# A change to a kernel

A Trainium2 kernel in raw Bass. Each change is traced through the code before it is run; then its result is given, and at the end why.

## The inputs

From the reference program:

~~~python
D_MODEL = 1024
BATCH = 1
SEQ = 2048
DEPTH = 2
DEC_BATCH = 1
DEC_SEQ = 64
PAST_LEN = 1024
CHUNK = 64
Q_BLOCK = 128
EPS = 1e-6
ROPE_BASE = 10000.0
MLA_HEADS = 8
QK_NOPE = 64
QK_ROPE = 32
V_HEAD = 64
Q_LORA = 384
KV_LORA = 256
M_HEADS = 4
M_DK = 64
M_DV = 128
G_HEADS = 8
G_DK = 128
G_DV = 128
CONV_W = 4
MIX_A = MLA_HEADS * V_HEAD + M_HEADS * M_DV
MIX_C = G_HEADS * G_DV
G_CONV_CH = 2 * G_HEADS * G_DK + G_HEADS * G_DV
IN_A_SIZES = (Q_LORA, KV_LORA, QK_ROPE, M_HEADS * M_DK, M_HEADS * M_DK, M_HEADS * M_DV,
              M_HEADS, M_HEADS, M_HEADS * M_DV, MIX_A)
IN_C_SIZES = (G_CONV_CH, G_HEADS, G_HEADS, MIX_C)
IN_A_DIM = sum(IN_A_SIZES)
IN_C_DIM = sum(IN_C_SIZES)
kernel_name = 'hybrid_mla_mlstm_gdn_stream_step'
~~~

## The kernel

This version passes the check below. Parts that the changes do not touch are left out, as marked.

~~~python
from contextlib import ExitStack
import concourse.bass as bass
from concourse import mybir
F32 = mybir.dt.float32
ALU = mybir.AluOpType
ACT = mybir.ActivationFunctionType
AXX = mybir.AxisListType.X
P = 128
D = 1024
SEQ = 2048
DEC = 64
PAST = 1024
KD = D // P
# ... lines 14 to 18 left out
DQ = DN + DR
# ... lines 20 to 23 left out
C_Q, C_KV, C_MQ, C_MV, C_G, C_MO, C_Z, W_A = 0, 384, 672, 1184, 1696, 1704, 2216, 3240
W_C = GC + 2 * GH + GH * GD
# ... lines 26 to 31 left out
class Chain:
    def __init__(self, eng, sem, per_round=0):
        self.eng, self.sem, self.n, self.base, self.k = eng, sem, per_round, 0, 0
    def round(self, t):
        assert self.k in (0, self.n), (self.k, self.n)
        self.base, self.k = t * self.n, 0
    def link(self, ins):
        self.k += 1
        ins.then_inc(self.sem, 1)
        self.eng.wait_ge(self.sem, self.base + self.k)
def later(count):
    return not isinstance(count, int) or count > 0
def tile_rounds(eng, body):
    for t in range(2):
        body(t, t, 0, t + 1)
    with eng.Fori(1, NT // 2 - 1) as i:
        for u in range(2):
            body(i * 2 + u, u, i, i * 2 + u + 1)
# ... lines 50 to 108 stand in the diff
        def sb(name, shape):
            return ctx.enter_context(nc.sbuf_tensor(name, shape, F32))
# ... lines 111 to 117 stand in the diff
            ("consts_in", "vec_in", "bcast_in", "cols_done", "cols_out", "silu_t", "silu_done", "own", "zeroed"))
        block = ctx.enter_context(nc.Block())
        @block.sync
        def _(sp):
            sp.dma_start(K["cs"][:, :, :], io["cos_sin"].rearrange("p (t c) -> p t c", c=DR)).then_inc(consts_in, 16)
            sp.dma_start(K["consts"][:, :, :], io["consts"].rearrange("p (c n) -> p c n", n=P)).then_inc(consts_in, 16)
            at = 0
            for name, n in (("c_prompt", 8), ("c_sample", 8), ("a_b_ada", 24), ("a_g_norm", 8), ("a_g_q_a", 3),
                            ("c_b_ada", 24), ("c_g_norm", 8)):
                src = io[name]
                src = src.rearrange("a (r p) -> (a r) p", p=P) if len(src.shape) == 2 else \
                    src.rearrange("(r p) -> r p", p=P)
# ... lines 130 to 136 stand in the diff
                              ("g_gout", "c_g_out"), ("a_log", "c_a_log"),
                              ("dt_b", "c_dt_bias")):
                src = io[name]
                if len(src.shape) == 2:
                    src = src.rearrange("a b -> (a b)")
                act.dma_start(K[dst], src.partition_broadcast(P)).then_inc(bcast_in, 16)
            act.wait_ge(cols_out, 1)
            nc.scalar.activation(tc[:, :], K["cols"][:, 0:16], ACT.Tanh, scale=0.5).then_inc(silu_t, 1)
            act.wait_ge(bcast_in, 16 * 7)
            mod.store(act, sc["gate"])
        @block.tensor
        def _(pe):
            ident = K["consts"][:, 0, :]
            pe.wait_ge(consts_in, 32)
            pe.wait_ge(vec_in, 16 * 8)
# ... lines 152 to 158 stand in the diff
            dve.wait_ge(cols_done, 2)
            nc.vector.tensor_copy(K["cols"][:, :], ps_vec[:, 0:83]).then_inc(cols_out, 1)
            ch.link(nc.vector.tensor_copy(K["wconv"][:, :], ps_vec[:, 128:224]))
# ... lines 162 to 168 stand in the diff
            nc.gpsimd.memset(K["abb"][:, :, :], 0.0).then_inc(zeroed, 1)
            nc.gpsimd.memset(K["expo"][:, :], -0.5).then_inc(zeroed, 1)
            pool.wait_ge(zeroed, 3)
def load_wkv(sp, io, wk, wv, loaded):
    w = io["a_w_kv_b"]
    for k in range(2):
        for dst, c0 in ((wk, 0), (wv, DN)):
            sp.dma_start(dst[:, k, :].rearrange("p (h d) -> p h d", d=DN),
                         w[k * P:(k + 1) * P, :, c0:c0 + DN]).then_inc(loaded, 16)
def project_a(nc, io, sc, K):
    with ExitStack() as ctx:
        def sb(name, shape):
            return ctx.enter_context(nc.sbuf_tensor("a_" + name, shape, F32))
        def sem(name):
            return nc.alloc_semaphore("a_" + name)
        w_in = sb("w_in", [P, KD, W_A])
# ... lines 185 to 187 left out
        x = [sb(f"x{u}", [P, D]) for u in range(2)]
        xn = sb("xn", [P, D])
        hT = [sb(f"hT{u}", [P, KD, P]) for u in range(2)]
        junk = sb("junk", [P, D])
# ... lines 192 to 205 left out
        pst = [ctx.enter_context(nc.psum_tensor(f"a_pst{i}", [P, 4, P], F32)) for i in range(2)]
        psp = [ctx.enter_context(nc.psum_tensor(f"a_psp{i}", [P, 512], F32)) for i in range(2)]
        bank = [ctx.enter_context(nc.psum_tensor(f"a_bank{i}", [P, 512], F32)) for i in range(4)]
# ... lines 209 to 227 left out
        block = ctx.enter_context(nc.Block())
        @block.sync
        def _(sp):
            names = list(PARTS)
            for name, (c0, c1) in PARTS.items():
# ... lines 233 to 237 left out
                sp.dma_start(w_in[:, :, c0:c1], io["a_w_in"][:, c0:c1].rearrange("(k p) n -> p k n", p=P)).then_inc(part_in[name], 16)
            def store(t, u, i, nxt):
                n = rows(t)
                sp.wait_ge(lat_scaled, t + 1)
                out = io["p_kv"][bass.ds(t * P, P), :] if n == P else io["s_kv"]
                sp.dma_start(out, ckr[:n, 0:KVL]).then_inc(st_c, 16)
                b, c = slot("mv", t)
                sp.wait_ge(freed[b], c)
                sp.dma_start(sc["ym"][bass.ds(t * P, n), 0:S_G], ym[:n, :]).then_inc(st_y, 16)
                b, c = slot("v", t)
                sp.wait_ge(freed[b], c)
                sp.wait_ge(roped, t + 1)
                out = io["p_kr"][bass.ds(t * P, P), :] if n == P else io["s_kr"]
                sp.dma_start(out, qf[:n, H, DN:]).then_inc(st_r, 16)
                sp.dma_start(sc["v"][bass.ds(t * P, n), :], v[:n, :]).then_inc(st_v, 16)
                sp.wait_ge(gates_out, t + 1)
                sp.dma_start(sc["ym"][bass.ds(t * P, n), S_G:S_W], gt[:n, :]).then_inc(st_g, 16)
            tile_rounds(sp, store)
# ... lines 256 to 279 left out
        def _(pe):
            def turn_x(t):
                n = rows(t)
                pe.wait_ge(x_scaled, t + 1)
                for k in range(KD):
# ... lines 285 to 292 left out
            def proj(t, u, name, c0, w):
                n = rows(t)
                o, done = claim(name, t)
                for k in range(KD):
                    mm = nc.tensor.matmul(o[:n, 0:w], hT[u][:, k, :n], w_in[:, k, c0:c0 + w],
                                          start=(k == 0), stop=(k == KD - 1))
# ... lines 299 to 357 left out
        def _(act):
            ch = Chain(act, act_own, 1)
            def square_x(t, u, i):
                n = rows(t)
                act.wait_ge(x_in[u], 16 * (i + 1))
                nc.scalar.activation(junk[:n, :], x[u][:n, :], ACT.Square, scale=float(D) ** -0.5,
                                     accum_out=xs[:n, 0:1]).then_inc(x_squared, 1)
                act.wait_ge(x_squared, t + 1)
            def turned_x(t, u):
                n = rows(t)
                s = PROMPT if n == P else SAMPLE
                for k in range(KD):
                    if k % 4 == 0:
                        act.wait_ge(xT_done, 2 * t + 1 + k // 4)
                    ins = nc.scalar.activation(hT[u][:, k, :n], pst[k // 4][:, k % 4, :n], ACT.Identity,
                                               bias=K["shift"][:, 0, k, s:s + 1], scale=K["scale"][:, 0, k, s:s + 1])
# ... lines 374 to 381 left out
            def body(t, u, i, nxt):
                n = rows(t)
                ch.round(t)
                if nxt is not None:
                    square_x(nxt, 1 - u, i + u)
                for name, src, width, col in (("qa", qa, QL, 0), ("ckr", ckr, KVL, 1)):
                    b, c = slot(name, t)
                    act.wait_ge(freed[b], c)
                    ins = nc.scalar.activation(junk[:n, 0:width], src[:n, 0:width], ACT.Square,
                                               scale=float(width) ** -0.5, accum_out=ls[:n, col:col + 1])
# ... lines 392 to 406 left out
                nc.scalar.activation(tz[:n, 0, :], o[:n, :], ACT.Tanh, scale=0.5).then_inc(free, 1)
                o, free = take("z0", t)
                nc.scalar.activation(tz[:n, 1, :], o[:n, :], ACT.Tanh, scale=0.5).then_inc(z_tanh, 1)
                for half in range(2):
                    o, free = take(f"q{half}", t)
                    nc.scalar.activation(qf[:n, half * 4:half * 4 + 4, :],
                                         o[:n, 0:384].rearrange("p (h d) -> p h d", d=DQ), ACT.Copy,
                                         scale=float(DQ) ** -0.5).then_inc(free, 1)
# ... lines 415 to 419 left out
                nc.scalar.activation(tz[:n, 2, :], o[:n, :], ACT.Tanh, scale=0.5).then_inc(z_tanh, 1)
# ... lines 421 to 434 left out
        def _(dve):
            ch = Chain(dve, dve_own, 14)
            def scale_x(t, u):
                n = rows(t)
                dve.wait_ge(x_squared, t + 1)
                nc.vector.tensor_scalar(xs[:n, 1:2], xs[:n, 0:1], EPS, None, ALU.add).then_inc(x_mean, 1)
# ... lines 441 to 449 left out
            def body(t, u, i, nxt):
                n = rows(t)
                ch.round(t)
# ... lines 453 to 461 left out
                nc.vector.tensor_scalar(ls[:n, 2:4], ls[:n, 0:2], EPS, None, ALU.add).then_inc(lat_mean, 1)
# ... lines 463 to 467 left out
                nc.vector.tensor_tensor(K["mif"][:n, bass.ds(t, 1), :].rearrange("p a g -> p (a g)"),
                                        o[:n, 0:8], K["b_if"][:n, :], ALU.add).then_inc(free, 1)
# ... lines 470 to 480 left out
                ch.link(nc.vector.tensor_scalar(tz[:n, 0:2, :], tz[:n, 0:2, :], 1.0, 0.5, ALU.add, ALU.mult))
# ... lines 482 to 500 left out
                nc.vector.tensor_tensor(x2, rt[:n, 2], rt[:n, 3], ALU.add).then_inc(roped, 1)
# ... lines 502 to 508 left out
                ch.link(nc.vector.tensor_scalar(tz[:n, 2, :], tz[:n, 2, :], 1.0, 0.5, ALU.add, ALU.mult))
# ... lines 510 to 518 left out
def project_past(nc, io, sc, K):
    with ExitStack() as ctx:
        def sb(name, shape):
            return ctx.enter_context(nc.sbuf_tensor("b_" + name, shape, F32))
        def sem(name):
            return nc.alloc_semaphore("b_" + name)
        wk = sb("wk", [P, 2, H * DN])
        wv = sb("wv", [P, 2, H * DV])
        c = sb("c", [P, NP, KVL])
        kr = sb("kr", [P, NP, DR])
# ... lines 529 to 535 stand in the diff
                             "st_v", "st_k", "own"))
        ident = K["consts"][:, 0, :]
        block = ctx.enter_context(nc.Block())
        @block.sync
        def _(sp):
            load_wkv(sp, io, wk, wv, w_in)
            sp.dma_start(c[:, :, :], io["cache_kv_latent"].rearrange("(t p) c -> p t c", p=P)).then_inc(c_in, 16)
            sp.dma_start(kr[:, :, :], io["cache_k_rope"].rearrange("(t p) c -> p t c", p=P)).then_inc(c_in, 16)
# ... lines 544 to 551 left out
        def _(pe):
            pe.wait_ge(w_in, 64)
            pe.wait_ge(c_in, 32)
            for t in range(NP):
# ... lines 556 to 561 left out
                nc.tensor.transpose(psr[:DR, 0:P], kr[:, t, :], ident).then_inc(turned, 1)
                pe.wait_ge(turned_out, t + 1)
                for k in range(2):
                    mm = nc.tensor.matmul(psv[:, :], cT[:, k, :], wv[:, k, :], start=(k == 0), stop=(k == 1))
                mm.then_inc(v_done, 1)
                for hp in range(4):
                    for k in range(2):
# ... lines 569 to 584 stand in the diff
            for t in range(NP):
                ch.round(t)
                dve.wait_ge(turned, t + 1)
                nc.vector.tensor_copy(cT[:, :, :], pst[:, 0:256].rearrange("p (k n) -> p k n", n=P)).then_inc(turned_out, 1)
                cols = slice(t * P, (t + 1) * P)
                ch.link(nc.vector.tensor_copy(kT[DN:DQ, :, cols], psr[:DR, 0:P].unsqueeze(1).broadcast_to([DR, H, P])))
                dve.wait_ge(k_done, t + 1)
# ... lines 592 to 598 stand in the diff
            return ctx.enter_context(nc.sbuf_tensor("c_" + name, shape, F32))
        def sem(name):
            return nc.alloc_semaphore("c_" + name)
        HALF = 8
        kT = sb("kT", [DQ, H, SEQ + DEC])
        v = sb("v", [P, NT + 1, H * DV])
        q = [sb(f"q{u}", [DQ, H, P]) for u in range(2)]
# ... lines 606 to 614 left out
        ps = ctx.enter_context(nc.psum_tensor("c_ps", [P, SEQ], F32))
        pst = [ctx.enter_context(nc.psum_tensor(f"c_pst{i}", [P, 4, P], F32)) for i in range(2)]
        pso = [ctx.enter_context(nc.psum_tensor(f"c_pso{i}", [P, 4, P], F32)) for i in range(2)]
# ... lines 618 to 625 left out
        turned = sem("turned")
# ... lines 627 to 666 left out
        block = ctx.enter_context(nc.Block())
# ... lines 668 to 716 left out
        def _(pe):
            def scores(s):
# ... lines 719 to 726 left out
                for i in range(pieces[t]):
# ... lines 728 to 730 left out
                    for a in range(c0, c1, 512):
                        b = min(a + 512, c1)
                        o = place[s, i] * HALF * P + a - c0
                        mm = nc.tensor.matmul(ps[:n, o:o + b - a], q[k % 2][:, h, :n],
                                              kT[:, h, col0[t] + a:col0[t] + b], start=True, stop=True)
                    mm.then_inc(scored, 1)
            def turn(s, g):
# ... lines 738 to 746 left out
                mm.then_inc(turned, 1)
# ... lines 748 to 795 left out
        def copy_turned(eng, copy, s, g):
# ... lines 797 to 799 left out
            eng.wait_ge(turned, c)
# ... lines 801 to 806 left out
        def _(act):
            def copy(out, src):
                return nc.scalar.activation(out, src, ACT.Copy)
            for s in STEPS:
                mine = copies(s - 1, 1) if 1 <= s <= N else []
                for i in range(2):
                    if i < len(mine):
                        copy_turned(act, copy, s - 1, mine[i])
                    if s < N and i < pieces[head(s)[0]]:
                        t, h = head(s)
                        n = rows(t)
                        if i == 0:
                            act.wait_ge(row_max, s + 1)
                            if s >= 2:
                                act.wait_ge(turned, last_group(s - 2))
                        c0, c1 = i * HALF * P, min((i + 1) * HALF * P, keys[t])
                        o = place[s, i] * HALF * P
                        nc.scalar.activation(prob[s % 2][:n, c0:c1], ps[:n, o:o + c1 - c0], ACT.Exp,
# ... lines 825 to 834 left out
        def _(dve):
            ch = Chain(dve, den_own)
            for s in STEPS:
                if s < N:
                    t, h = head(s)
                    n = rows(t)
                    for i in range(pieces[t]):
# ... lines 842 to 844 left out
                        if t != TS and i == pieces[t] - 1:
                            d = o + c1 - c0 - P
                            nc.vector.tensor_tensor(ps[:, d:d + P], ps[:, d:d + P], diag, ALU.add).then_inc(masked, 1)
                            dve.wait_ge(masked, mask_no[s])
                        if pieces[t] == 1:
                            nc.vector.tensor_reduce(negmax[:n, s % 2:s % 2 + 1], ps[:n, o:o + c1 - c0], AXX, ALU.max,
                                                    negate=True).then_inc(row_max, 1)
                        else:
                            nc.vector.tensor_reduce(part[:n, s % 2, i:i + 1], ps[:n, o:o + c1 - c0], AXX,
# ... lines 854 to 862 left out
                if s >= 12 and s == H * k + 12:
                    t, u = order[k], k % 2
                    n = rows(t)
                    if pieces[t] == 2:
                        ch.link(nc.vector.tensor_tensor(sums[u][:n, :, 0], sums[u][:n, :, 0], sums[u][:n, :, 1],
                                                        ALU.add))
# ... lines 869 to 877 left out
def mlstm(nc, io, sc, K):
    with ExitStack() as ctx:
        def sb(name, shape):
            return ctx.enter_context(nc.sbuf_tensor("m_" + name, shape, F32))
        def sem(name):
            return nc.alloc_semaphore("m_" + name)
        w_out = sb("w_out", [P, KD, D])
        gate = sb("gate", [P, 2, D])
# ... lines 886 to 888 left out
        mix = [sb(f"mix{u}", [P, D]) for u in range(2)]
        x = [sb(f"x{u}", [P, D]) for u in range(2)]
        xo = sb("xo", [P, D])
# ... lines 892 to 914 left out
        mixT = sb("mixT", [P, KD, P])
        bank = [ctx.enter_context(nc.psum_tensor(f"m_bank{i}", [P, 512], F32)) for i in range(8)]
        filled = [sem(f"filled{b}") for b in range(8)]
        freed = [sem(f"freed{b}") for b in range(8)]
        w_in, init_in, init_set, init_own, g_cut, m_ready, e_ready, qw_ready, kw_ready = (
            sem(n) for n in ("w_in", "init_in", "init_set", "init_own", "g_cut", "m_ready", "e_ready", "qw_ready",
# ... lines 921 to 926 left out
        ident, upto, after, negm, ones = (K["consts"][:, j, :] for j in (0, 1, 2, 4, 6))
        eye4 = K["consts"][0:MH, 0, 0:MH]
        def at(name, t):
            last = isinstance(t, int) and t == TS
            first = isinstance(t, int) and t == 0
            return {"qk": (0, 2 * t + 1), "numA": (0, 2 * t + 2), "numB": (1, 2 * t + 1), "mixT0": (1, 2 * t + 2),
                    "CA": (2, t + 1), "CB": (3, t + 1),
                    "gT": (4, 1 if first else 3 * t), "D": (4, 2 if first else 3 * t + 1),
# ... lines 935 to 943 left out
        def take(eng, name, t):
            b, c = at(name, t)
            eng.wait_ge(filled[b], c)
            return bank[b], freed[b]
        def used(eng, name, t):
            b, c = at(name, t)
            eng.wait_ge(freed[b], c)
        def by_head(ap, n, width=P):
            return ap.rearrange("p (h n) -> p h n", n=width)[:, :, :n]
        block = ctx.enter_context(nc.Block())
        @block.sync
        def _(sp):
            sp.dma_start(w_out[:, :, :], io["a_w_out"].rearrange("(k p) n -> p k n", p=P)).then_inc(w_in, 16)
            for s in range(2):
                sp.dma_start(gate[:, s, :], sc["gate"][s, 0, :].partition_broadcast(P)).then_inc(w_in, 16)
# ... lines 959 to 991 left out
            with nc.allow_non_contiguous_dma(reason="normalisers and maxima, 512 values"):
                for s, pre in enumerate("ps"):
                    sp.dma_start(io[pre + "_C"].rearrange("h k v -> k h v"), C[s][:, :, 0:MV]).then_inc(out_stored, 16)
                    sp.dma_start(io[pre + "_n"].rearrange("h k -> k h").unsqueeze(2), C[s][:, :, MV:]).then_inc(out_stored, 16)
                    last = mrow[1][:, P - 1:P] if s == PROMPT else mrow[0][:, DEC - 1:DEC]
                    sp.dma_start(io[pre + "_m"].rearrange("a h -> h a"), last).then_inc(out_stored, 16)
# ... lines 998 to 1019 left out
        def _(pe):
# ... lines 1021 to 1045 left out
            def project(t, half):
# ... lines 1047 to 1050 left out
                for k in range(KD):
                    mm = nc.tensor.matmul(o[:n, :], mixT[:, k, :n], w_out[:, k, half * 512:(half + 1) * 512],
                                          start=(k == 0), stop=(k == KD - 1))
# ... lines 1054 to 1057 left out
            def body(t, u, i, nxt):
# ... lines 1059 to 1061 left out
                o, done = claim(pe, "D", t)
# ... lines 1063 to 1082 left out
                if isinstance(t, int) and t == 1:
                    pe.wait_ge(w_in, 48)
# ... lines 1085 to 1128 left out
        def _(act):
            act.wait_ge(lf_e, 1)
            nc.scalar.activation(lt[:, :, :], lt[:, :, :], ACT.Exp, scale=-1.0).then_inc(lf_l, 1)
            act.wait_ge(lf_l, 1)
            nc.scalar.activation(lt[:, :, :], lt[:, :, :], ACT.Ln, bias=1.0).then_inc(lf_l, 1)
            def split_heads(dst, o, n, free, scale=1.0):
                nc.scalar.activation(dst[:, 0:MH:2, :n], by_head(o[0:MK, 0:2 * P], n), ACT.Copy, scale=scale)
                nc.scalar.activation(dst[:, 1:MH:2, :n], by_head(o[MK:P, 0:2 * P], n), ACT.Copy,
                                     scale=scale).then_inc(free, 1)
            def copies(t, u):
                n = rows(t)
                for name, dst, scale in (("qT", qT, 1.0), ("kT", kT, MK ** -0.5)):
                    o, free = take(act, name, t)
                    split_heads(dst, o, n, free, scale)
# ... lines 1143 to 1148 left out
            def body(t, u, i, nxt):
# ... lines 1150 to 1154 left out
                used(act, "D", t)
# ... lines 1156 to 1165 left out
        def _(dve):
            ch = Chain(dve, init_own)
# ... lines 1168 to 1175 left out
            prep = Chain(dve, lf_ready, 4)
            own = Chain(dve, dve_own, 10)
# ... lines 1178 to 1181 left out
            def maxima(t, u):
                n = rows(t)
                prep.round(t)
# ... lines 1185 to 1190 left out
                prep.link(nc.vector.tensor_tensor_scan(mrow[u][:, :n], grow[:, 1, :n], grow[:, 0, :n], prev,
                                                       ALU.add, ALU.max))
# ... lines 1193 to 1198 left out
            def residual(t, u, half):
# ... lines 1200 to 1205 left out
                nc.vector.tensor_tensor(xo[:n, c], o[:n, :], gate[:n, s, c], ALU.mult).then_inc(free, 1)
                used(dve, f"y{half}", t)
                ins = nc.vector.tensor_tensor(xo[:n, c], xo[:n, c], x[u][:n, c], ALU.add)
                if half == 0:
                    own.link(ins)
# ... lines 1211 to 1215 left out
            def body(t, u, i, nxt):
# ... lines 1217 to 1219 left out
                own.round(t)
                o, free = take(dve, "D", t)
                nc.vector.tensor_tensor(e[:n, :, :n], by_head(o[:n, :], n),
                                        negm[:n, :n].unsqueeze(1).broadcast_to([n, MH, n]), ALU.add).then_inc(free, 1)
# ... lines 1224 to 1237 left out
                if isinstance(t, int) and t == 1:
                    dve.wait_ge(w_in, 48)
                if first:
                    own.link(nc.vector.tensor_copy(dn[:, 0:1], negm[:, 0:1]))
# ... lines 1242 to 1245 left out
                for half in range(2):
                    o = num[half][0][:n, 0:2 * (MV + 1)].rearrange("p (h v) -> p h v", v=MV + 1)
                    own.link(nc.vector.tensor_copy(dn[:n, 2 * half:2 * half + 2], o[:, :, MV]))
                own.link(nc.vector.scalar_tensor_tensor(dn[:n, 0:4], dn[:n, 0:4], -1.0, dn[:n, 0:4], ALU.mult, ALU.max))
                own.link(nc.vector.tensor_tensor(dn[:n, 0:4], dn[:n, 0:4], ex[u][:n, 12:16], ALU.max))
                own.link(nc.vector.reciprocal(dn[:n, 4:8], dn[:n, 0:4]))
# ... lines 1252 to 1257 left out
                own.link(nc.vector.tensor_tensor(hq[:n, :, :], hm[:n, :, :], hm[:n, :, :], ALU.mult))
                own.link(nc.vector.tensor_reduce(ms[:n, 0:4], hq[:n, :, :], AXX, ALU.add))
                nc.vector.tensor_scalar(ms[:n, 4:8], ms[:n, 0:4], 1.0 / MV, EPS, ALU.mult, ALU.add).then_inc(h_mean, 1)
                dve.wait_ge(h_rstd, t + 1)
                own.link(nc.vector.tensor_tensor(hm[:n, :, :], hm[:n, :, :],
# ... lines 1263 to 1267 left out
                own.link(nc.vector.tensor_tensor(C[s][:, :, :], C[s][:, :, :],
                                                 ex[u][0:MK, 8:12].unsqueeze(2).broadcast_to([MK, MH, MV + 1]), ALU.mult))
                nc.vector.tensor_tensor(C[s][:, 0:2, :], C[s][:, 0:2, :],
                                        oA[0:MK, 0:2 * (MV + 1)].rearrange("p (h v) -> p h v", v=MV + 1), ALU.add).then_inc(freeA, 1)
                oB, freeB = take(dve, "CB", t)
                nc.vector.tensor_tensor(C[s][:, 2:4, :], C[s][:, 2:4, :],
                                        oB[0:MK, 0:2 * (MV + 1)].rearrange("p (h v) -> p h v", v=MV + 1), ALU.add).then_inc(freeB, 1)
            tile_rounds(dve, body)
            own.round(NT + 1)
            residual(TS, 0, 0)
            residual(TS, 0, 1)
def project_c(nc, io, sc, K):
    with ExitStack() as ctx:
        def sb(name, shape):
            return ctx.enter_context(nc.sbuf_tensor("d_" + name, shape, F32))
        def sem(name):
            return nc.alloc_semaphore("d_" + name)
        NB = GC // P
        W = 4 * P
        w_in = sb("w_in", [P, KD, W_C])
        x = sb("x", [P, D])
        xn = sb("xn", [P, D])
        xs = sb("xs", [P, 3])
        junk = sb("junk", [P, P])
        hT = [sb(f"hT{u}", [P, KD, W]) for u in range(2)]
# ... lines 1293 to 1302 left out
        pst = [ctx.enter_context(nc.psum_tensor(f"d_pst{i}", [P, 4, P], F32)) for i in range(2)]
        bank = [ctx.enter_context(nc.psum_tensor(f"d_bank{i}", [P, 512], F32)) for i in range(3)]
        tok = [ctx.enter_context(nc.psum_tensor(f"d_tok{i}", [P, 4, P], F32)) for i in range(2)]
        psc = ctx.enter_context(nc.psum_tensor("d_psc", [P, 512], F32))
        filled = [sem(f"filled{b}") for b in range(3)]
        freed = [sem(f"freed{b}") for b in range(3)]
        turned = [sem(f"turned{b}") for b in range(2)]
# ... lines 1310 to 1313 left out
        (headed, tailed, convolved, tanhed, silu_done, squared, q_mean, q_rstd, z_tanh, own, act_own) = (
            sem(n) for n in ("headed", "tailed", "convolved", "tanhed", "silu_done", "squared", "q_mean", "q_rstd",
                             "z_tanh", "own", "act_own"))
# ... lines 1317 to 1322 left out
        w_sem = [sem(f"w_in{j}") for j in range(len(parts))]
        ROUNDS = [[TS]] + [list(range(r, r + 4)) for r in range(0, NT, 4)]
        xtiles = [t for r in ROUNDS for t in r]
        class Item:
            def __init__(self, kind, r, a=0, b=0):
                self.kind, self.r, self.a, self.b = kind, r, a, b
                self.n = DEC if r == 0 else P
                self.tiles = len(ROUNDS[r]) if r is not None else 0
                self.w = self.n * self.tiles
# ... lines 1332 to 1382 left out
        block = ctx.enter_context(nc.Block())
        @block.sync
        def _(sp):
            sp.dma_start(prow[:, :], io["state_gdn_conv"].rearrange("j (b p) -> (j b) p", p=P)).then_inc(past_in, 16)
            for j, (c0, c1) in enumerate(parts):
                if j >= 2:
                    sp.wait_ge(w_sem[j - 2], 16)
                sp.dma_start(w_in[:, :, c0:c1], io["c_w_in"][:, c0:c1].rearrange("(k p) n -> p k n", p=P)).then_inc(w_sem[j], 16)
            for w in work:
                if w.kind == "z":
                    row = ROUNDS[w.r][w.a] * P
                    sp.wait_ge(freed[w.bank], w.held)
                    sp.dma_start(sc["z"][row:row + w.n, w.b * 512:(w.b + 1) * 512], zo[:w.n, :]).then_inc(st_z, 16)
# ... lines 1396 to 1440 left out
        def _(pe):
            pe.wait_ge(past_in, 16)
            nc.tensor.transpose(psc[:, 0:3 * NB], prow[:, :], ident[0:3 * NB, 0:3 * NB]).then_inc(pastT, 1)
            for w in work:
# ... lines 1445 to 1451 left out
                if w.kind == "x":
                    pe.wait_ge(x_scaled, w.k + 1)
                    for k in range(KD):
# ... lines 1455 to 1459 left out
                elif w.kind == "block":
                    if w.a == 0:
                        pe.wait_ge(hT_done, 2 * rounds_x[w.r])
                    for k in range(KD):
                        mm = nc.tensor.matmul(o[:, 0:w.w], w_in[:, k, w.a * P:(w.a + 1) * P], hT[w.r % 2][:, k, 0:w.w],
                                              start=(k == 0), stop=(k == KD - 1))
                    mm.then_inc(filled[w.bank], 1)
                elif w.kind in ("z", "ab"):
                    c0, width = (GC + 16 + w.b * 512, 512) if w.kind == "z" else (GC, 16)
                    for k in range(KD):
                        mm = nc.tensor.matmul(o[:n, 0:width], hT[w.r % 2][:, k, w.a * P:w.a * P + n],
                                              w_in[:, k, c0:c0 + width], start=(k == 0), stop=(k == KD - 1))
                    mm.then_inc(filled[w.bank], 1)
                elif w.kind == "turn":
# ... lines 1474 to 1479 left out
                    mm.then_inc(turned[u], 1)
# ... lines 1481 to 1487 left out
        def _(act):
            ch = Chain(act, act_own)
            tails = 0
            for w in work:
                n = w.n
                if w.kind == "norm":
# ... lines 1494 to 1496 left out
                    nc.scalar.activation(xn[:n, :], x[:n, :], ACT.Square, scale=float(D) ** -0.5,
                                         accum_out=xs[:n, 0:1]).then_inc(x_squared, 1)
                    act.wait_ge(x_squared, w.k + 1)
                elif w.kind == "x":
                    s = SAMPLE if w.r == 0 else PROMPT
                    for k in range(KD):
                        if k % 4 == 0:
                            act.wait_ge(xT_done, 2 * w.k + 1 + k // 4)
                        ins = nc.scalar.activation(hT[w.r % 2][:, k, w.a * P:w.a * P + n], pst[k // 4][:, k % 4, :n],
                                                   ACT.Identity, bias=K["shift"][:, 1, k, s:s + 1],
                                                   scale=K["scale"][:, 1, k, s:s + 1])
# ... lines 1508 to 1520 left out
                elif w.kind == "z":
# ... lines 1522 to 1525 left out
                    nc.scalar.activation(tz[:n, :], bank[w.bank][:n, :], ACT.Tanh, scale=0.5).then_inc(z_tanh, 1)
                elif w.kind == "turn":
                    u = w.k % 2
                    act.wait_ge(turned[u], w.k // 2 + 1)
# ... lines 1530 to 1554 left out
        def _(dve):
            ch = Chain(dve, own)
# ... lines 1557 to 1560 left out
            for w in work:
                n = w.n
                if w.kind == "norm":
                    dve.wait_ge(x_squared, w.k + 1)
                    nc.vector.tensor_scalar(xs[:n, 1:2], xs[:n, 0:1], EPS, None, ALU.add).then_inc(x_mean, 1)
# ... lines 1566 to 1569 left out
                elif w.kind == "block":
# ... lines 1571 to 1577 left out
                    for j in range(1, CW):
                        ins = nc.vector.scalar_tensor_tensor(cv[:, 0:w.w], xb[u][:, j:j + w.w], tap[j],
                                                             cv[:, 0:w.w], ALU.mult, ALU.add)
# ... lines 1581 to 1584 left out
                    if w.k >= 2:
                        dve.wait_ge(turned[u], w.k // 2)
                    nc.vector.scalar_tensor_tensor(sl[u][:, 0:w.w], th[:, 0:w.w], 1.0, cv[:, 0:w.w],
                                                   ALU.add, ALU.mult).then_inc(silu_done, 1)
                elif w.kind == "turn" and w.a < 2 * GH:
                    u, m = w.k % 2, w.tiles
                    dve.wait_ge(squared, w.q + 1)
                    nc.vector.tensor_scalar(ss[:n, 4:4 + m], ss[:n, 0:m], EPS, float(GD) if w.a < GH else 1.0,
                                            ALU.add, ALU.mult).then_inc(q_mean, 1)
# ... lines 1594 to 1609 left out
def deltanet(nc, io, sc, K):
    with ExitStack() as ctx:
        def sb(name, shape):
            return ctx.enter_context(nc.sbuf_tensor("g_" + name, shape, F32))
        def sem(name):
            return nc.alloc_semaphore("g_" + name)
        w_out = sb("w_out", [P, KD, D])
        gate = sb("gate", [P, 2, D])
# ... lines 1618 to 1640 left out
        (w_in, state_in, state_set, out_stored, own, par_d, par_a) = (
            sem(n) for n in ("w_in", "state_in", "state_set", "out_stored", "own", "par_d", "par_a"))
# ... lines 1643 to 1672 left out
        def take(eng, name, t):
            b, c = at(name, t)
            eng.wait_ge(filled[b], c)
            return bank[b], freed[b]
        def used(eng, name, t):
            b, c = at(name, t)
            eng.wait_ge(freed[b], c)
# ... lines 1680 to 1683 left out
        def state_is(eng, t, c):
            if isinstance(t, int) and t == TS:
                eng.wait_ge(state_in, 16)
            elif isinstance(t, int) and t == 0:
                eng.wait_ge(state_set, 1)
# ... lines 1689 to 1692 left out
        def _(sp):
# ... lines 1694 to 1703 left out
            sp.dma_start(w_out[:, :, :], io["c_w_out"].rearrange("(k p) n -> p k n", p=P)).then_inc(w_in, 16)
            for s in range(2):
                sp.dma_start(gate[:, s, :], sc["gate"][s, 1, :].partition_broadcast(P)).then_inc(w_in, 16)
            sp.dma_start(g_fin[:, :], io["g_final"].partition_broadcast(P)).then_inc(w_in, 16)
# ... lines 1708 to 1725 left out
            for s, pre in enumerate("ps"):
                for c in GR:
                    used(sp, f"dS{c}", NT - 1 if s == PROMPT else TS)
                sp.dma_start(io[pre + "_S"].rearrange("h k v -> k h v"), S[s][:, :, :]).then_inc(out_stored, 16)
# ... lines 1730 to 1734 left out
        def _(pe):
# ... lines 1736 to 1753 left out
            def body(t, u, i, nxt):
# ... lines 1755 to 1779 left out
                    nc.tensor.matmul(view(o, n, n), const["after"][:n, :n], gm[:n, heads(c), :n],
                                     start=True, stop=True).then_inc(done, 1)
# ... lines 1782 to 1793 left out
                if isinstance(t, int) and t == 1:
                    pe.wait_ge(w_in, 64)
# ... lines 1796 to 1838 left out
        def _(act):
            nc.scalar.activation(ea[:, :], K["a_log"], ACT.Exp).then_inc(par_a, 1)
            act.wait_ge(par_d, 1)
            nc.scalar.activation(soft[:, :, :], soft[:, :, :], ACT.Exp, scale=-1.0).then_inc(par_a, 1)
            act.wait_ge(par_a, 2)
            nc.scalar.activation(soft[:, :, :], soft[:, :, :], ACT.Ln, bias=1.0).then_inc(par_a, 1)
            nc.scalar.activation(bt[:, :, :], K["abb"][:, :, GH:], ACT.Tanh, scale=0.5).then_inc(par_a, 1)
# ... lines 1846 to 1952 left out
        def _(dve):
# ... lines 1954 to 1962 left out
            nc.vector.tensor_scalar(bt[:, :, :], bt[:, :, :], 1.0, 0.5, ALU.add, ALU.mult).then_inc(par_d, 1)
# ... lines 1964 to 1966 left out
            def add_y(t, u, half):
# ... lines 1968 to 1973 left out
                nc.vector.tensor_tensor(yo[:n, w], o[:n, :], gate[:n, s, w], ALU.mult).then_inc(free, 1)
                used(dve, f"y{half}", t)
                nc.vector.tensor_tensor(x[u][:n, w], x[u][:n, w], yo[:n, w], ALU.add).then_inc(x2_ready, 1)
            def final(t, u):
                n = rows(t)
                dve.wait_ge(x2_squared, t + 1)
                nc.vector.tensor_scalar(fs[:n, 1:2], fs[:n, 0:1], EPS, None, ALU.add).then_inc(x2_mean, 1)
# ... lines 1981 to 1983 left out
            def body(t, u, i, nxt):
# ... lines 1985 to 1988 left out
                for c in GR:
# ... lines 1990 to 1996 left out
                    nc.vector.tensor_tensor(TT[:n, heads(c), :n], TT[:n, heads(c), :n],
                                            eye[:n, :, :n].broadcast_to([n, 4, n]), ALU.add).then_inc(t0_ready, 1)
# ... lines 1999 to 2006 left out
                if isinstance(t, int) and t == 1:
                    dve.wait_ge(w_in, 64)
                if not first:
                    add_y(t - 1, 1 - u, 0)
                for k in range(LL):
# ... lines 2012 to 2015 left out
                    for c in GR:
                        o, free = take(dve, f"X{k}{c}", t)
                        nc.vector.tensor_tensor(Y[:n, heads(c), :n], view(o, n, n), eye[:n, :, :n].broadcast_to([n, 4, n]),
                                                ALU.add).then_inc(free, 1)
# ... lines 2020 to 2031 left out
                for c in GR:
                    o, free = take(dve, f"dS{c}", t)
                    dve.wait_ge(sd_ready, 2 * t + c + 1)
                    nc.vector.tensor_tensor(S[s][:, heads(c), :], Sd[:, heads(c), :], view(o, P, P), ALU.add).then_inc(free, 1)
                    o, free = take(dve, f"AU{c}", t)
                    used(dve, f"QS{c}", t)
                    nc.vector.tensor_tensor(o_sb[:n, heads(c), :], o_sb[:n, heads(c), :], view(o, n, P), ALU.add).then_inc(free, 1)
# ... lines 2039 to 2044 left out
                nc.vector.tensor_scalar(ms[:n, GH:2 * GH], ms[:n, 0:GH], 1.0 / GD, EPS, ALU.mult, ALU.add).then_inc(o_mean, 1)
# ... lines 2046 to 2067 left out
        io[name] = io[name][0]
# ... lines 2069 to 2072 left out
        sc = {"ym": scratch("ym", (T, S_W)), "v": scratch("v", (T, H * DV)), "kT": scratch("kT", (DQ, H, T)),
              "qT": scratch("qT", (DQ, H, T)), "pv": scratch("pv", (PAST, H * DV)),
              "pkT": scratch("pkT", (DQ, H, PAST)), "x1": scratch("x1", (T, D)),
              "mix": scratch("mix", (T, D)), "qkv": scratch("qkv", (T, GC)), "z": scratch("z", (T, D)), "gate": scratch("gate", (2, 2, D))}
        K = {}
# ... lines 2078 to 2110 left out
    arrays, io = {}, {}
# ... lines 2112 to 2115 left out
        io[name] = nc.dram_tensor(f"in_{name}", a.shape, mybir.dt.from_np(a.dtype), kind="ExternalInput").ap()
    for name, shape in OUTPUTS:
        io[name] = nc.dram_tensor(f"out_{name}", shape, F32, kind="ExternalOutput").ap()
# ... lines 2119 to 2121 left out
~~~

## The check

Each version is built for the chip and then run in the instruction-level simulator with its race detector on. The run must end, and the outputs must be finite and agree with the reference within bounds. A version can fail by a data race, a semaphore race, a deadlock, NaN or inf, wrong values, a read of memory that it has not written, or a refusal by the build. The simulator fills memory that was never written with NaN and refuses most reads of bytes that still belong to an earlier tile. The race detector takes semaphore waits and drains, with what follows from them, as order. Queue order serves between TensorE's matmuls and transposes, except in the row-tile case below; on another engine it does not order a compute instruction's write after an earlier compute instruction's read, whatever the distance. It also counts as data races, when nothing orders them, two engines on one PSUM bank and 32-partition quadrant, reads included; two matmuls from different row tiles of one tiling mode into one bank and quadrant; and two Pool instructions in which different Q7 cores both read or both write the same 16 partitions, the cores being counted from each operand's start partition. A wait on an engine's compute instruction covers its earlier compute instructions. Most reads of SBUF or PSUM bytes last written under another tensor's name are refused, padding included.

## Change 1, to the kernel above

~~~diff
--- before.py
+++ after.py
@@ -50,59 +50,66 @@
     for t in range(NT - 2, NT + 1):
         body(t, t % 2, t // 2, t + 1 if t < TS else None)
 class Modulation:
-    def __init__(self, nc, ctx, K, pre, layer):
-        self.nc, self.K, self.layer = nc, K, layer
-        self.w = [ctx.enter_context(nc.sbuf_tensor(f"{pre}wada{j}", [P, KD, D], F32)) for j in range(3)]
-        self.row = ctx.enter_context(nc.sbuf_tensor(pre + "mod_row", [2, 2 * D], F32))
-        self.gate = ctx.enter_context(nc.sbuf_tensor(pre + "mod_gate", [2, D], F32))
-        self.mt = ctx.enter_context(nc.sbuf_tensor(pre + "mt", [P, 16, 2], F32))
-        self.ps = ctx.enter_context(nc.psum_tensor(pre + "ps_mod", [P, 512], F32))
-        self.ps_row = [ctx.enter_context(nc.psum_tensor(f"{pre}ps_row{i}", [P, 512], F32)) for i in range(3)]
-        self.w_in = [nc.alloc_semaphore(f"{pre}wada_in{j}") for j in range(3)]
-        self.bias_in, self.row_done, self.row_out, self.turned, self.own, self.gate_stored = (
-            nc.alloc_semaphore(pre + n) for n in ("bias_in", "row_done", "row_out", "mod_turned", "mod_own", "gate_stored"))
-    def load(self, sp, w, b):
-        sp.dma_start(self.gate[:, :], b[2 * D:3 * D].partition_broadcast(2)).then_inc(self.bias_in, 16)
+    def __init__(self, nc, ctx, K):
+        self.nc, self.K = nc, K
+        self.w = [ctx.enter_context(nc.sbuf_tensor(f"p0_wada{j}", [P, KD, D], F32)) for j in range(3)]
+        self.row = ctx.enter_context(nc.sbuf_tensor("p0_mod_row", [2, 2 * D], F32))
+        self.gate = ctx.enter_context(nc.sbuf_tensor("p0_mod_gate", [2, 2, D], F32))
+        self.mt = ctx.enter_context(nc.sbuf_tensor("p0_mt", [P, 16, 2], F32))
+        self.ps = ctx.enter_context(nc.psum_tensor("p0_ps_mod", [P, 512], F32))
+        self.ps_row = [ctx.enter_context(nc.psum_tensor(f"p0_ps_row{i}", [P, 512], F32)) for i in range(3)]
+        self.w_in = [nc.alloc_semaphore(f"p0_wada_in{j}") for j in range(3)]
+        self.bias_in = [nc.alloc_semaphore(f"p0_bias_in{r}") for r in range(2)]
+        self.row_done, self.row_out, self.turned, self.own, self.gate_stored = (
+            nc.alloc_semaphore("p0_" + n) for n in ("row_done", "row_out", "mod_turned", "mod_own", "gate_stored"))
+    def load(self, sp, w, b, layer):
+        sp.dma_start(self.gate[:, layer, :], b[2 * D:3 * D].partition_broadcast(2)).then_inc(self.bias_in[layer], 16)
         for j in range(3):
+            if layer:
+                sp.wait_ge(self.row_done, 2 * j + 2)
             sp.dma_start(self.w[j][:, :, :], w[:, j * D:(j + 1) * D].rearrange("(k p) n -> p k n", p=P)).then_inc(self.w_in[j], 16)
     def store(self, eng, gate):
-        eng.wait_ge(self.row_out, 6)
-        eng.dma_start(gate[:, self.layer, :], self.gate[:, :]).then_inc(self.gate_stored, 16)
-        eng.wait_ge(self.gate_stored, 16)
-    def tensor(self, pe):
+        eng.wait_ge(self.row_out, 12)
+        for layer in range(2):
+            eng.dma_start(gate[:, layer, :], self.gate[:, layer, :]).then_inc(self.gate_stored, 16)
+        eng.wait_ge(self.gate_stored, 32)
+    def tensor(self, pe, layer):
         nc = self.nc
         for q in range(6):
-            pe.wait_ge(self.w_in[q // 2], 16)
-            if q >= 3:
-                pe.wait_ge(self.row_out, q - 2)
+            pe.wait_ge(self.w_in[q // 2], 16 * (layer + 1))
+            if 6 * layer + q >= 3:
+                pe.wait_ge(self.row_out, 6 * layer + q - 2)
             for k in range(KD):
                 mm = nc.tensor.matmul(self.ps_row[q % 3][0:2, :], self.K["silu_c"][:, k:16:KD],
                                       self.w[q // 2][:, k, q % 2 * 512:(q % 2 + 1) * 512],
                                       start=(k == 0), stop=(k == KD - 1))
             mm.then_inc(self.row_done, 1)
-        pe.wait_ge(self.row_out, 4)
+        pe.wait_ge(self.row_out, 6 * layer + 4)
+        if layer:
+            pe.wait_ge(self.own, 1)
         for b in range(16):
             mm = nc.tensor.transpose(self.ps[:, 2 * b:2 * b + 2], self.row[:, b * P:(b + 1) * P],
                                      self.K["consts"][0:2, 0, 0:2])
         mm.then_inc(self.turned, 1)
-    def vector(self, dve):
-        nc, K, ch, mt = self.nc, self.K, Chain(dve, self.own), self.mt
+    def vector(self, dve, layer):
+        nc, K, ch, mt = self.nc, self.K, Chain(dve, self.own, 4), self.mt
+        ch.round(layer)
         for q in range(6):
             o = self.ps_row[q % 3][0:2, :]
-            dve.wait_ge(self.row_done, q + 1)
+            dve.wait_ge(self.row_done, 6 * layer + q + 1)
             if q < 4:
                 nc.vector.tensor_copy(self.row[:, q * 512:(q + 1) * 512], o).then_inc(self.row_out, 1)
             else:
                 w = slice((q - 4) * 512, (q - 3) * 512)
-                dve.wait_ge(self.bias_in, 16)
-                nc.vector.tensor_tensor(self.gate[:, w], o, self.gate[:, w], ALU.add).then_inc(self.row_out, 1)
-        b0, g0 = ((16, 40), (51, 75))[self.layer]
-        dve.wait_ge(self.turned, 1)
+                dve.wait_ge(self.bias_in[layer], 16)
+                nc.vector.tensor_tensor(self.gate[:, layer, w], o, self.gate[:, layer, w], ALU.add).then_inc(self.row_out, 1)
+        b0, g0 = ((16, 40), (51, 75))[layer]
+        dve.wait_ge(self.turned, layer + 1)
         ch.link(nc.vector.tensor_tensor(mt[:, :, :], self.ps[:, 0:32].rearrange("p (b s) -> p b s", s=2),
                                         K["cols"][:, b0:b0 + 16].unsqueeze(2).broadcast_to([P, 16, 2]), ALU.add))
-        ch.link(nc.vector.tensor_copy(K["shift"][:, self.layer, :, :], mt[:, 0:8, :]))
+        ch.link(nc.vector.tensor_copy(K["shift"][:, layer, :, :], mt[:, 0:8, :]))
         ch.link(nc.vector.tensor_scalar(mt[:, 8:16, :], mt[:, 8:16, :], 1.0, None, ALU.add))
-        ch.link(nc.vector.tensor_tensor(K["scale"][:, self.layer, :, :], mt[:, 8:16, :],
+        ch.link(nc.vector.tensor_tensor(K["scale"][:, layer, :, :], mt[:, 8:16, :],
                                         K["cols"][:, g0:g0 + 8].unsqueeze(2).broadcast_to([P, 8, 2]), ALU.mult))
 def setup(nc, io, sc, K):
     with ExitStack() as ctx:
@@ -111,7 +118,7 @@
         vec = sb("vec", [83, P])
         crow = sb("crow", [96, P])
         tc = sb("tc", [P, 16])
-        mod = Modulation(nc, ctx, K, "p0_", 0)
+        mod = Modulation(nc, ctx, K)
         ps_vec = ctx.enter_context(nc.psum_tensor("ps_vec", [P, 512], F32))
         consts_in, vec_in, bcast_in, cols_done, cols_out, silu_t, silu_done, own, zeroed = (
             nc.alloc_semaphore(f"p0_{n}") for n in
@@ -130,7 +137,8 @@
                 sp.dma_start(vec[at:at + n, :], src).then_inc(vec_in, 16)
                 at += n
             sp.dma_start(crow[:, :], io["c_w_conv"].rearrange("j (b p) -> (j b) p", p=P)).then_inc(vec_in, 16)
-            mod.load(sp, io["a_w_ada"], io["a_b_ada"])
+            mod.load(sp, io["a_w_ada"], io["a_b_ada"], 0)
+            mod.load(sp, io["c_w_ada"], io["c_b_ada"], 1)
         @block.scalar
         def _(act):
             for dst, name in (("g_kv", "a_g_kv_a"), ("g_mout", "a_g_out"), ("b_i", "a_b_i"), ("b_f", "a_b_f"),
@@ -152,7 +160,8 @@
             nc.tensor.transpose(ps_vec[:, 0:83], vec[:, :], ident[0:83, 0:83]).then_inc(cols_done, 1)
             nc.tensor.transpose(ps_vec[:, 128:224], crow[:, :], ident[0:96, 0:96]).then_inc(cols_done, 1)
             pe.wait_ge(silu_done, 1)
-            mod.tensor(pe)
+            for layer in range(2):
+                mod.tensor(pe, layer)
         @block.vector
         def _(dve):
             ch = Chain(dve, own)
@@ -162,7 +171,8 @@
             dve.wait_ge(silu_t, 1)
             ch.link(nc.vector.tensor_scalar(tc[:, :], tc[:, :], 1.0, 0.5, ALU.add, ALU.mult))
             nc.vector.tensor_tensor(K["silu_c"][:, :], tc[:, :], K["cols"][:, 0:16], ALU.mult).then_inc(silu_done, 1)
-            mod.vector(dve)
+            for layer in range(2):
+                mod.vector(dve, layer)
         @block.gpsimd
         def _(pool):
             nc.gpsimd.memset(K["mif"][:, :, :], 0.0).then_inc(zeroed, 1)
@@ -529,7 +539,6 @@
         cT = sb("cT", [P, 2, P])
         kT = sb("kT", [DQ, H, PAST])
         v = sb("v", [P, NP, H * DV])
-        mod = Modulation(nc, ctx, K, "b_", 1)
         pst, psr, psv, psk = (ctx.enter_context(nc.psum_tensor(f"b_ps{i}", [P, 512], F32)) for i in range(4))
         w_in, c_in, turned, turned_out, v_done, v_out, k_done, k_out, st_v, st_k, own = (
             sem(n) for n in ("w_in", "c_in", "turned", "turned_out", "v_done", "v_out", "k_done", "k_out",
@@ -569,16 +578,13 @@
                         mm = nc.tensor.matmul(psk[:, hp * P:(hp + 1) * P], wk[:, k, hp * P:(hp + 1) * P],
                                               cT[:, k, :], start=(k == 0), stop=(k == 1))
                 mm.then_inc(k_done, 1)
-            mod.tensor(pe)
         @block.scalar
         def _(act):
             act.wait_ge(w_in, 64)
             act.wait_ge(c_in, 32)
-            mod.load(act, io["c_w_ada"], io["c_b_ada"])
             for t in range(NP):
                 act.wait_ge(v_done, t + 1)
                 nc.scalar.activation(v[:, t, :], psv[:, :], ACT.Copy).then_inc(v_out, 1)
-            mod.store(act, sc["gate"])
         @block.vector
         def _(dve):
             ch = Chain(dve, own, 2)
@@ -592,7 +598,6 @@
                 o = psk[:, :].rearrange("p (h n) -> p h n", n=P)
                 ch.link(nc.vector.tensor_copy(kT[0:DN, 0:H:2, cols], o[0:DN]))
                 nc.vector.tensor_copy(kT[0:DN, 1:H:2, cols], o[DN:P]).then_inc(k_out, 1)
-            mod.vector(dve)
 def attend(nc, io, sc, K):
     with ExitStack() as ctx:
         def sb(name, shape):
~~~

### Trace

**Step 1. Hunks in order.**
- `Modulation.__init__`: prefix and layer arguments dropped; `gate` becomes [2, 2, D]; `bias_in` becomes two semaphores; one each of `row_done`, `row_out`, `turned`, `own`, `gate_stored`.
- `load`: takes `layer`; for layer 1, SP waits on `row_done` before refilling `w[j]`.
- `store`: waits for `row_out` 12, sends two DMAs, waits for 32.
- `tensor`: counts shifted by 6 per layer, a `row_out` wait before each early bank reuse, and `own` >= 1 before the layer 1 transposes into `ps`.
- `vector`: Chain with 4 links per round, `ch.round(layer)`, counts shifted, `gate`/`shift`/`scale` indexed by `layer`.
- `setup`: one `Modulation(nc, ctx, K)`; two loads on SP, two `tensor` calls on PE, two `vector` calls on DVE.
- `project_past`: the object, load, tensor, store and vector calls are removed.

**Step 2. Weight buffers.** Can the layer 1 DMA overwrite weights still being read? Layer 0 matmul groups q=0,1 read `w[0]`, q=2,3 read `w[1]`, q=4,5 read `w[2]`. Each group ends with `mm.then_inc(self.row_done, 1)`. The refill waits are `2 * j + 2`: 2, 4, 6. `row_done` 2 comes from the last matmul of q=1, and that covers the earlier ones. For j=2, value 6 is the last matmul of q=5. All reads precede the refill.

**Step 3. `w_in` counts.** Could the second DMA's 16 satisfy the wait for 16? Layer 0 waits for `w_in[j]` >= 16 at q=2j and q=2j+1. The second increment belongs to a DMA issued after `row_done` reaches 2j+2, hence after both waits. Layer 1 waits for 32, both DMAs complete. The Trainium skill (DMA page) warns about two in-flight DMAs sharing one semaphore; here the first has fully landed before the second is issued. `bias_in` could have had that trouble, since both bias DMAs may be in flight, but it is split per layer and each wait is 16.

**Step 4. `ps_row` banks.** With g = 6·layer + q, 6 mod 3 is 0, so the bank is g mod 3 and the previous user is g−3. DVE's increment after that read makes `row_out` g−2.
- g=3: bank 0, wait 1.
- g=6 (layer 1, q=0): bank 0, previous g=3, wait 4.
- g=8: bank 2, previous g=5, wait 6.
- g=11: bank 2, previous g=8, wait 9.

DVE reads g after `row_done` g+1: for layer 1, 7 to 12. PE and DVE therefore never meet in one of these banks. The in-place gate adds at q=4,5 also increment `row_out`, so each layer gives six and the total is 12.

**Step 5. `row`.** Layer 1 DVE copies overwrite `row` from q=0. The layer 0 readers are the 16 transposes, whose last increments `turned`. DVE passed `dve.wait_ge(self.turned, layer + 1)` = 1 inside `vector(dve, 0)` before it enters layer 1. In the other direction, PE waits for `row_out` 10 before the layer 1 transposes; values 7 to 10 are exactly the four copies. Closed both ways.

**Step 6. `ps`.** Layer 1 transposes rewrite the bank that DVE read in layer 0. That read is only the first link (`self.ps[:, 0:32]`), and it raises `own` to 1. PE waits `self.own, 1`. Later links touch only `mt`, `cols`, `shift` and `scale`. The layer 1 read waits for `turned` 2. While PE runs layer 1 matmuls as DVE reads `ps`, the banks differ, as each tensor is a full [P, 512] F32 bank.

**Step 7. Chain.** Each call makes a new Chain with k=0, so `round`'s assertion holds. Layer 0: base 0, waits 1 to 4. Layer 1: base 4, waits 5 to 8. There are four links: `mt` add, shift copy, scalar add, scale. `mt` is rewritten at layer 1 only after the layer 0 read in the fourth link was waited on. Without the base, layer 1 waits of 1 to 4 would have been void; `self.base, self.k = t * self.n, 0` supplies it.

**Step 8. Does some cycle of waits exist?** SP j=0 needs `row_done` 2, which needs `silu_done` and layer 0 weights; all the loads feeding those are earlier on SP. PE finishes layer 0 using `row_out` up to 4. DVE then needs `row_done` 6 and `turned` 1, both reachable. PE layer 1 q=3 needs `row_out` 7, from DVE q=0 after `row_done` 7. Activation issues its broadcasts and `silu_t` before `mod.store`, so its wait for 12 blocks nobody. No cycle.

**Step 9. Gate.** Layer 1 bias lands in `gate[:, 1, :]`, bytes 4096 to 8191 of each row, disjoint from layer 0. DVE reads it after `bias_in[1]` 16. The stores wait for `row_out` 12, covering increments 5, 6, 11 and 12. Destination `gate[:, layer, :]` of scratch (2, 2, D) is [2, D], as is the source. Both stores write distinct DRAM bytes, and `gate_stored` 32 demands both. `mlstm` reads `[s, 0, :]`, `deltanet` `[s, 1, :]`.

**Step 10. Values and columns.** Vector offsets: c_prompt 0, c_sample 8, a_b_ada 16, a_g_norm 40, a_g_q_a 48, c_b_ada 51, c_g_norm 75, end 83. Layer 1 uses b0=51 and g0=75, correct. `cols` is visible to DVE through `cols_out`, then Activation's `silu_t`, on which DVE waits. `silu_c` is written before `silu_done`, which PE awaits; layer 1 reads it again unchanged. `shift`/`scale` layer 1 slots were legal indices before, and `project_c` reads `[:, 1, ...]`.

**Step 11. Space and names.** `gate` adds 4 KiB to a setup holding 96 KiB of weights and a few small tensors; the K sizes are partly left out, but the growth is small. PSUM: `ps`, three rows and `ps_vec`, five banks as before. Printed names `p0_own` and `p0_mod_own` differ, and `p0_bias_in0/1` are new and unique.

**Step 12. `project_past` removals.** No remaining printed wait there uses the removed semaphores. `k_done`, `k_out`, `v_done`, `v_out` and `turned` belong to the remaining code. Activation keeps its waits for 64 and 32, met by the SP loads. The lines holding SP's stores are left out, but the removed code fed a separate `Modulation` object. Addresses shift, but every printed PSUM read follows a write under the same tensor in the same iteration.

**Step 13. Weighing.** No fault was found. The riskiest new accesses are the refill of `w[j]`, closed by `sp.wait_ge(self.row_done, 2 * j + 2)`, and the reuse of `ps`, closed by `pe.wait_ge(self.own, 1)`. The remaining doubt lies in the omitted phase boundaries and K allocations. The forecast is that the version passes.

Verdict before the run: it passes the check (chance of passing: 94 in 100).

### Result

The version passed the check. It also gave the right result on a Trainium2 chip.

## Why change 1 passed

A near version failed with a semaphore race:

~~~text
SemaphoreRace: DVE (I-268) waits for semaphore $103 p0_bias_in >= 16, which can be met by SP (I-62) (incremented it to 16) and also by SP (I-66) (incremented it to 32): on hardware the wait may pass after either.
~~~

From that version to this one:

~~~diff
--- before.py
+++ after.py
@@ -60,8 +60,9 @@
         self.ps_row = [ctx.enter_context(nc.psum_tensor(f"p0_ps_row{i}", [P, 512], F32)) for i in range(3)]
         self.w_in = [nc.alloc_semaphore(f"p0_wada_in{j}") for j in range(3)]
-        self.bias_in, self.row_done, self.row_out, self.turned, self.own, self.gate_stored = (
-            nc.alloc_semaphore("p0_" + n) for n in ("bias_in", "row_done", "row_out", "mod_turned", "mod_own", "gate_stored"))
+        self.bias_in = [nc.alloc_semaphore(f"p0_bias_in{r}") for r in range(2)]
+        self.row_done, self.row_out, self.turned, self.own, self.gate_stored = (
+            nc.alloc_semaphore("p0_" + n) for n in ("row_done", "row_out", "mod_turned", "mod_own", "gate_stored"))
     def load(self, sp, w, b, layer):
-        sp.dma_start(self.gate[:, layer, :], b[2 * D:3 * D].partition_broadcast(2)).then_inc(self.bias_in, 16)
+        sp.dma_start(self.gate[:, layer, :], b[2 * D:3 * D].partition_broadcast(2)).then_inc(self.bias_in[layer], 16)
         for j in range(3):
             if layer:
@@ -101,5 +102,5 @@
             else:
                 w = slice((q - 4) * 512, (q - 3) * 512)
-                dve.wait_ge(self.bias_in, 16 * (layer + 1))
+                dve.wait_ge(self.bias_in[layer], 16)
                 nc.vector.tensor_tensor(self.gate[:, layer, w], o, self.gate[:, layer, w], ALU.add).then_inc(self.row_out, 1)
         b0, g0 = ((16, 40), (51, 75))[layer]
~~~

The version holds because each layer's gate bias has its own semaphore. In `load`, the bias DMA stands before the loop that holds `sp.wait_ge(self.row_done, 2 * j + 2)`. Nothing on SP therefore keeps the layer 1 bias DMA back until the layer 0 bias has landed or been waited for.

The near version gave both DMAs to one `bias_in` and waited for `16 * (layer + 1)`. Its message says that the wait for 16 by I-268 can be met by I-62 (to 16) and by I-66 (to 32). These are the two bias loads, the only instructions that increment `bias_in`; the three layer 0 weight loads stand between them. The rule behind the message: an increment that a wait does not count must be ordered after that wait or after the increments that it counts. The DMA page adds that a DMA's 16 is made of per-engine increments, so two DMAs in flight can mix to reach 16 before the first has landed. DVE could then add a stale `self.gate[:, layer, w]`. Here `self.bias_in[layer]` with a wait for 16 admits only one DMA.

The shared `w_in[j]` is safe for another reason. Its second DMA waits for `row_done` 2, 4 or 6, and PE reaches each only after its waits for 16 have passed. Bank reuse, `row` and `ps` are ordered by the shifted `row_out`, `turned` and `self.own` waits.

The trace in hindsight. The forecast was right. Step 3 decided it: it saw that both bias DMAs may be in flight and that the split semaphore closes this, while `w_in[j]` is ordered through `row_done`. Steps 4 to 7 recount correctly: the `row_out` waits 1, 4, 6 and 9, `row_out` 10 before the layer 1 transposes, and Chain values 5 to 8. Step 12's "every printed PSUM read follows a write" rested on left-out lines for `pst`, whose transposes are not printed. Step 11's space judgement rested on unprinted K sizes. The result settles both, and the unseen phase boundaries, for this version.

To carry over. When two rounds of DMAs are put through one helper, check for each shared semaphore whether the second DMA can be issued before the wait on the first has passed and before the first is known to have landed; if it can, a larger count on the second wait does not help: give each its own semaphore, or hold the second DMA back with a wait on its issuer, as `w_in[j]` does through `row_done`, unless the first wait already asks for the sum of both, as `gate_stored` 32 does.
